# A change to a kernel

A Trainium2 kernel in raw Bass. Each change is traced through the code before it is run; then its result is given, and at the end why.

## The inputs

From the reference program:

~~~python
D_MODEL = 1024
BATCH = 1
SEQ = 256
DEPTH = 1
CHUNK = 64
RET_HEADS = 4
RET_DK = 128
RET_DV = 256
RET_QK_WIDTH = RET_HEADS * RET_DK
RET_V_WIDTH = RET_HEADS * RET_DV
LRU_WIDTH = 1024
LRU_BLOCKS = 4
LRU_BLOCK = LRU_WIDTH // LRU_BLOCKS
LRU_CONV = 4
LRU_C = 8.0
LRU_MIN_RAD = 0.9
LRU_MAX_RAD = 0.999
D_FF = 3 * D_MODEL
FFN_CONV = 3
ROPE_BASE = 10000.0
RMS_EPS = 1e-6
GN_EPS = 1e-6
IN_SIZES = (RET_QK_WIDTH, RET_QK_WIDTH, RET_V_WIDTH, RET_V_WIDTH,
            LRU_WIDTH, LRU_WIDTH, D_MODEL, D_MODEL)
D_IN = sum(IN_SIZES)
SPLIT_POINTS = tuple(sum(IN_SIZES[:i + 1]) for i in range(len(IN_SIZES) - 1))
DEPTH_2 = 2
D_MIX = D_MODEL
GLA_HEADS = 4
GLA_DV = 64
GLA_DK = GLA_DV // 2
GLA_GATE_RANK = 16
GLA_TAU = 16.0
GLA_CHUNK = 64
CONV_CH = D_MIX // 4
CONV_WIDTH = 31
SWA_Q_HEADS = 8
SWA_KV_HEADS = 2
SWA_HEAD_DIM = 64
SWA_WINDOW = 128
SWA_BLOCK = 128
D_FF_2 = 2816
LN_EPS = 1e-5
_drawn_inputs = setup_inputs
def setup_inputs(seed=0):
    out = dict(first_inputs(seed))
    for name, value in second_inputs(seed + 1).items():
        if name != "x":
            out[name + "_2"] = value
    return out
def setup_inputs(seed=0):
    import zlib
    import numpy as np
    out = dict(_drawn_inputs(seed))
    spreads = {}
    factors = {'merge_gate_b': 8.0,
     'ret_gn_w': 4.042,
     'lru_b_r': 52.164,
     'lru_b_i': 29.375,
     'ffn_conv_b': 2.881,
     'conv_ln_b_2': 3.617,
     'lru_conv_b': 3.187,
     'norm2_w': 2.786}
    for name, (base, spread) in spreads.items():
        noise = np.random.default_rng([zlib.crc32(name.encode()), seed]).standard_normal(out[name].shape)
        drawn = base * np.exp(spread * noise) if base else spread * noise
        out[name] = __import__('jax').numpy.asarray(drawn.astype(out[name].dtype))
    for name, factor in factors.items():
        out[name] = (out[name] * factor).astype(out[name].dtype)
    return out
~~~

## The kernel

This version passes the check below. Parts that the changes do not touch are left out, as marked.

~~~python
from contextlib import ExitStack
import numpy as np
import concourse.bass as bass
from concourse import mybir
F32 = mybir.dt.float32
F32R = mybir.dt.float32r
I32 = mybir.dt.int32
U8 = mybir.dt.uint8
ACT = mybir.ActivationFunctionType
ALU = mybir.AluOpType
AX = mybir.AxisListType.X
P = 128
T = 256
TT = T // P
D = 1024
KT = D // P
UC = 256
FT = UC // P
NS = 3
# ... lines 20 to 24 left out
SWH, SWD = 8, 64
GH, GDK, GDV = 4, 32, 64
TAPS = 31
LEV = 8
# ... lines 29 to 43 left out
UL_MIX = NF2 + 12
# ... lines 45 to 51 left out
G1_LRUO = 40
G1_OUT = 44
G1_UP = 48
G1_DOWN = G1_UP + NF1
G1_END = G1_DOWN + 4
GL_DOWN_A = NF2
GL_MIX = NF2 + 4
GL_WOUT = GL_MIX + 9
GL_UP_B = GL_WOUT + 4
GL_DOWN_B = GL_UP_B + NF2
GL = GL_DOWN_B + 4
# ... lines 63 to 69 stand in the diff
(ST_G0, ST_G1, ST_G2, ST_CMEAN, ST_GLA, ST_CVAR, ST_G3, ST_G4, ST_G5, ST_L) = range(10)
BANK_MIX, BANK_WOUT, BANK_UP_B = NF2 % 3, (NF2 + 9) % 3, (NF2 + 13) % 3
VCOL = 128
V1 = {"norm1": 0, "gate_b": 8, "gn": 24, "lconv_w": 32, "lconv_b": 64, "b_r": 72, "b_i": 80, "lam": 88,
      "norm2": 96, "norm_f": 104}
V1B = {"fconv_w": 0, "fconv_b": 72}
VL = {"norm": 0, "conv_w": 48, "conv_b": 110, "ln_g": 112, "ln_b": 114, "gla_g": 116}
def tables():
    t = {}
    a = np.arange(P)
    t["ident"] = np.eye(P)
# ... lines 81 to 89 left out
        after = (a[:, None] > mid[None, :]) & (a[:, None] <= a[None, :])
        before = (a[:, None] > a[None, :]) & (a[:, None] <= mid[None, :])
# ... lines 92 to 105 left out
    names, at, parts = {}, 0, []
# ... lines 107 to 113 left out
def after(eng, s, n, e=0):
# ... lines 115 to 118 left out
def build(nc, io, out):
    with ExitStack() as ctx:
        def sb(name, shape, dt=F32, scope=ctx):
            return scope.enter_context(nc.sbuf_tensor(name, shape, dt))
        def sem(name):
            return ctx.enter_context(nc.semaphore(name))
# ... lines 125 to 127 left out
        a_hi, a_lo = sb("a_hi", [P, KT, T], F32R), sb("a_lo", [P, KT, T], F32R)
# ... lines 129 to 135 left out
        ident, means, headsel = const("ident"), const("means"), const("headsel")
        masks = sb("masks", [P, LEV, P], U8)
        vecs = sb("vecs", [P, 4, VCOL])
        var2, rstd2 = sb("var2", [P, 2]), sb("rstd2", [P, 2])
# ... lines 140 to 160 left out
        v_ret = e4[:, :, :].rearrange("p (t a) n -> p t (a n)", t=TT)
        st_ret = sq[:, :, :].rearrange("p a b -> p (a b)")
        masks_f32 = e7[:, 0:4, :].rearrange("p k n -> p (k n)")
        pos_i, ang_t, ang = e4[:, 0, :].bitcast(I32), e5, e6
        ff = ExitStack()
        h_hi, h_lo = sb("h_hi", [P, NF1, T], F32R, scope=ff), sb("h_lo", [P, NF1, T], F32R, scope=ff)
        th, hb, ab = (sb(n, [P, NS, T], scope=ff) for n in ("th", "hb", "ab"))
        gu = sb("gu", [P, NS, 2, T], scope=ff)
        ff.close()
        m2 = ExitStack()
        ek = sb("ek", [P, 2, TT, LEV, P], scope=m2)
        qg, kg = sb("qg", [P, T], scope=m2), sb("kg", [P, T], scope=m2)
# ... lines 173 to 191 stand in the diff
        raw_loaded = [sem(f"raw_loaded{s}") for s in range(NS)]
        w_hi_ready, w_split, unit_used = sem("w_hi_ready"), sem("w_split"), sem("unit_used")
        rg_done, group_evac = sem("rg_done"), sem("group_evac")
        psm_full, psm_free, ps7_full, ps7_free, stat_full = (sem(n) for n in (
            "psm_full", "psm_free", "ps7_full", "ps7_free", "stat_full"))
        x_loaded, small_loaded, out_ready, out_stored = (sem(n) for n in (
            "x_loaded", "small_loaded", "out_ready", "out_stored"))
        pool_init, dve_chain, act_chain = sem("pool_init"), sem("dve_chain"), sem("act_chain")
        sq_sum, hb_ready = sem("sq_sum"), sem("hb_ready")
        x_ready, sq_ready, var_ready, rstd_ready, normed, a_hi_ready, a_split = (sem(n) for n in (
            "x_ready", "sq_ready", "var_ready", "rstd_ready", "normed", "a_hi_ready", "a_split"))
        mean_ready, var8_ready, rstd8_ready = sem("mean_ready"), sem("var8_ready"), sem("rstd8_ready")
        op_ready, op_hi_ready, op_split = sem("op_ready"), sem("op_hi_ready"), sem("op_split")
        th_ready, h_hi_ready, h_split, tap_ready, conv_done, csq_ready, cube_ready = (sem(n) for n in (
            "th_ready", "h_hi_ready", "h_split", "tap_ready", "conv_done", "csq_ready", "cube_ready"))
        ang_ready, trig_ready, swapped, rot_done, act_gate, lam_arg, lam_exp, lru_conv0, lru_act = (sem(n) for n in (
# ... lines 208 to 215 stand in the diff
            "og_sq", "yc_ready", "yc_sq", "silu_in", "silu_th", "ss_ready", "ss_exp", "p_ready"))
        N_SMALL = 7
        def rows(ap, r0=0, n=KT):
            return ap[r0:r0 + n * P, :].rearrange("(k p) n -> p k n", p=P)
        def pair2(bank):
            return bank.rearrange("p (a b) -> p a b", a=2)
        block = ctx.enter_context(nc.Block())
        @block.sync
        def _(sp):
            def fill(c, e, halves):
                s = c % NS
                if not (isinstance(e, int) and c + NS * e < NS):
                    after(sp, w_split, c - NS + 1, e * NS)
                for dst, src in halves(raw[s]):
                    sp.dma_start(dst, src).then_inc(raw_loaded[s], 16)
# ... lines 231 to 240 left out
            cols = [at + UC * i for at, m in ((0, 2), (512, 2), (1024, 4), (3072, 4), (4096, 4), (2048, 4))
# ... lines 242 to 261 left out
            with sp.Fori(0, 2) as i:
                for j in range(6):
                    src = rows(io["ffn_w_down"][0], KT * P * (j % 3))
                    fill(U1_DOWN + j, i * 2, plain(src[:, :, bass.ds(i * 512 + UC * (j // 3), UC)]))
            def ffn(c, l, f):
                g_rows, u_rows = rows(io["ffn_w_gate_2"][l, f]), rows(io["ffn_w_up_2"][l, f])
                fill(c, 0, pair(g_rows[:, :, 0:P], u_rows[:, :, 0:P]))
                with sp.Fori(0, (NF2 - 1) // 3) as i:
                    for j in range(3):
                        at = bass.ds(i * (3 * P) + (j + 1) * P, P)
                        fill(c + 1 + j, i, pair(g_rows[:, :, at], u_rows[:, :, at]))
                with sp.Fori(0, 2) as i:
                    for j in range(6):
                        n = min(KT, NF2 - KT * (j % 3))
                        src = rows(io["ffn_w_down_2"][l, f], KT * P * (j % 3), n)
                        fill(c + NF2 + j, i * 2, plain(src[:, :, bass.ds(i * 512 + UC * (j // 3), UC)], n))
            for l in range(LAYERS):
# ... lines 279 to 285 left out
                for n in range(2):
                    col = 1296 + P * n
# ... lines 288 to 294 left out
            sp.dma_start(out[0].rearrange("(t p) d -> p t d", p=P),
                         hn[:, :, :].rearrange("p (t a) n -> p t (a n)", t=TT)).then_inc(out_stored, 16)
# ... lines 297 to 346 left out
        def _(act):
# ... lines 348 to 352 left out
            def hi(c, e=0):
                if isinstance(e, int) and c + NS * e >= TOTAL_UNITS:
                    return
                s = c % NS
                queries = sum(q <= c and q % NS == s for q in QUERY_UNITS)
                after(act, raw_loaded[s], 32 * (c // NS + 1 + queries), e * 32)
                if not (isinstance(e, int) and c + NS * e < NS):
                    after(act, unit_used, c - NS + 1, e * NS)
                nc.scalar.activation(w_hi[s][:, :, :], raw[s][:, :, :], ACT.Copy).then_inc(w_hi_ready, 1)
# ... lines 362 to 437 left out
            for n in range(8):
# ... lines 439 to 445 left out
                dst = la if n < 4 else i_gate
                for f in range(2):
                    k = 2 * (n % 4) + f
                    col = 8 * (n // 4) + k
# ... lines 450 to 458 left out
            for n in range(8):
                hi(U1_GATES + n + 2)
                g = G1_GATES + n
                act.wait_ge(unit_used, U1_GATES + n + 1)
                dst = ga if n < 4 else gb
                for f in range(2):
                    k = 2 * (n % 4) + f
                    col = 16 + 8 * (n // 4) + k
                    nc.scalar.activation(dst[:, k, :], stream[g % 3][:, f * T:f * T + T], ACT.Tanh,
                                         bias=half_b[:, col:col + 1], scale=0.5).then_inc(act_gate, 1)
# ... lines 469 to 482 left out
            def hidden_hi(j, e3, ready, before):
                after(act, ready, before + j + 1, e3)
                dst = h_hi[:, j, :] if isinstance(e3, int) else h_hi[:, bass.ds(e3 + j, 1), :].rearrange("p o n -> p (o n)")
                nc.scalar.activation(dst, hb[:, j % 3, :], ACT.Copy).then_inc(h_hi_ready, 1)
            def ff1_step(j, e, e3):
                def col(name, extra):
                    at = V1B[name] + extra + j
                    return vecs[:, 1, at:at + 1] if isinstance(e3, int) else vecs[:, 1, bass.ds(e3 + at, 1)]
                after(act, unit_used, U1_UP + j + 1, e3)
                nc.scalar.activation(cg[:, j % 3, :], stream[j % 3][:, 0:T], ACT.Identity, bias=col("fconv_b", 0),
                                     scale=col("fconv_w", 2 * NF1)).then_inc(tap_ready, 1)
# ... lines 494 to 498 left out
                nc.scalar.activation(cub[:, j % 3, :], cg[:, j % 3, :], ACT.Square).then_inc(csq_ready, 1)
# ... lines 500 to 535 left out
            for l in range(LAYERS):
                c0, g0 = U1_END + UL * l, G1_END + GL * l
                psm0, ps70, st0, op0 = PSM_1 + PSM_L * l, PS7_1 + PS7_L * l, ST_1 + ST_L * l, 7 + 2 * l
# ... lines 539 to 542 left out
                cm, gm = c0 + UL_MIX, g0 + GL_MIX
                def bank(n):
                    return stream[(BANK_MIX + n) % 3]
                def read_out(n, *parts):
                    act.wait_ge(unit_used, cm + n + 1)
                    for dst, src, scale in parts:
                        ins = nc.scalar.activation(dst, src, ACT.Copy, scale=scale)
                    ins.then_inc(group_evac, 1)
# ... lines 551 to 555 left out
                act.wait_ge(ps7_full, ps70 + PS7_Z + 1)
                link(nc.scalar.activation(lg[:, 0, :], ps7[:, 0:T], ACT.Abs))
                nc.scalar.activation(lg[:, 0, :], lg[:, 0, :], ACT.Exp, scale=-1.0).then_inc(ez_ready, 1)
                hi(cm + 4)
                read_out(2, (ca[:, :, :], pair2(bank(2)[:, :]), 0.5))
                hi(cm + 5)
                act.wait_ge(unit_used, cm + 4)
                nc.scalar.activation(th2[:, :, :], pair2(bank(3)[:, :]), ACT.Tanh, scale=0.5).then_inc(group_evac, 1)
                hi(cm + 6)
                act.wait_ge(lev_ready, l + 1)
                for t in range(TT):
                    for m in range(2):
                        ins = nc.scalar.activation(ek[:, 0, t, 4 * m:4 * m + 4, :],
                                                   psm[:, 2 * t + m, :].rearrange("p (n i) -> p n i", n=4), ACT.Exp)
                    ins.then_inc(e_ready, 1)
                read_out(4, (ks[:, :], bank(4)[:, 0:T], 1.0),
                         (vs[:, :, :], bank(4)[:, T:2 * T].rearrange("p (t n) -> p t n", t=TT), 1.0))
                hi(cm + 7)
# ... lines 574 to 581 stand in the diff
                act.wait_ge(ss_ready, l + 1)
                nc.scalar.activation(mx[:, 2, :], mx[:, 2, :], ACT.Exp)
# ... lines 584 to 589 stand in the diff
                act.wait_ge(sums_ready, l + 1)
# ... lines 591 to 610 stand in the diff
                operand_hi(b_hi[:, 2:4, :], hn[:, 2:4, :], op(op0 + 2))
                operand_hi(b_hi[:, 4:8, :].rearrange("p (b f) n -> p b (f n)", b=2), psm[:, 0:2, :], (pv_full, l + 1))
                for n in range(4):
                    hi(cm + 11 + n)
                    bank_squares(cm + 9 + n, stream[(BANK_WOUT + n) % 3], n)
                x_hi(3 * l + 2, 2 + l, 32)
                ffn(c0 + UL_UP_B, g0 + GL_UP_B, (2 * l + 1) * NF2)
        @block.vector
        def _(dve):
            V = nc.vector
            chain = {"n": 0, "e": 0}
            count = {"a_lo": 0, "op_lo": 0}
            def mark(ins):
                chain["n"] += 1
                ins.then_inc(dve_chain, 1)
# ... lines 626 to 635 left out
            def operand_lo(dst, src, hi_part):
                count["op_lo"] += 1
                dve.wait_ge(op_hi_ready, count["op_lo"])
                V.tensor_tensor(dst, src, hi_part.bitcast(F32), ALU.subtract).then_inc(op_split, 1)
            def variance(st):
                dve.wait_ge(stat_full, st + 1)
                V.tensor_scalar(var2[:, :], ps7[:, 0:2], RMS_EPS, None, ALU.add).then_inc(var_ready, 1)
            def inv_rms(st, p7):
                variance(st)
                dve.wait_ge(ps7_full, p7 + 1)
                V.tensor_copy(rb[:, :], ps7[:, T:2 * T]).then_inc(ps7_free, 1)
                dve.wait_ge(ps7_free, p7 + 1)
            def pre_norm(st, p7, group, col):
                inv_rms(st, p7)
                def lo_tile(k):
                    count["a_lo"] += 1
                    dve.wait_ge(a_hi_ready, count["a_lo"])
# ... lines 653 to 661 left out
            def x_lo(k, group, col):
                count["a_lo"] += 1
                dve.wait_ge(a_hi_ready, count["a_lo"])
                V.scalar_tensor_tensor(out=a_lo[:, k, :], in0=x[:, k, :], scalar=vecs[:, group, col + k:col + k + 1],
                                       in1=a_hi[:, k, :].bitcast(F32), op0=ALU.mult, op1=ALU.subtract).then_inc(a_split, 1)
# ... lines 667 to 673 left out
            def post_norm(st, p7, next_gain=None):
                variance(st)
                dve.wait_ge(ps7_full, p7 + 1)
                at = []
                for k in range(KT + 2):
                    if k < KT:
# ... lines 680 to 682 left out
                        else:
                            ins.then_inc(ps7_free, 1)
                    if 1 <= k <= KT:
                        if k < KT:
                            dve.wait_ge(dve_chain, at[k - 1])
                        else:
                            dve.wait_ge(ps7_free, p7 + 1)
# ... lines 690 to 719 left out
            dve.wait_ge(psm_full, PSM_X + 1)
            for n in range(4):
                ins = V.tensor_copy(x[:, 2 * n:2 * n + 2, :], pair2(psm[:, n, :]))
            ins.then_inc(psm_free, 1)
# ... lines 724 to 773 left out
            at = [0] * KT
            for n in range(4):
# ... lines 776 to 787 left out
                if n < 3:
                    tap = 2 - n
                    for k in range(KT):
# ... lines 791 to 794 left out
                        col = V1["lconv_w"] + 8 * tap + k
# ... lines 796 to 803 left out
            def heads(tile, b):
# ... lines 805 to 850 left out
            for n in range(8):
                lo(U1_GATES + n + 2)
                dve.wait_ge(act_gate, 20 + 2 * n + 2)
                dst = (ga if n < 4 else gb)[:, 2 * (n % 4):2 * (n % 4) + 2, :]
# ... lines 855 to 874 left out
            for n in range(4):
# ... lines 876 to 880 left out
                dst = ga[:, 2 * n:2 * n + 2, :]
                V.tensor_tensor(dst, dst, pair2(stream[g % 3][:, :]), ALU.mult).then_inc(group_evac, 1)
            for n in range(4):
# ... lines 884 to 886 left out
                dst, acc = gb[:, 2 * n:2 * n + 2, :], ga[:, 2 * n:2 * n + 2, :]
# ... lines 888 to 893 left out
            for n in range(4):
# ... lines 895 to 897 left out
                dst = x[:, 2 * n:2 * n + 2, :]
# ... lines 899 to 912 left out
            def ff1_step(j, e, e3):
                def col(tap):
                    at = V1B["fconv_w"] + NF1 * tap + j
# ... lines 916 to 918 left out
                bank, c = stream[j % 3], cg[:, j % 3, :]
# ... lines 920 to 946 left out
            for n in range(4):
# ... lines 948 to 950 left out
                dst = x[:, 2 * n:2 * n + 2, :]
# ... lines 952 to 990 left out
            for l in range(LAYERS):
                c0, g0 = U1_END + UL * l, G1_END + GL * l
                psm0, ps70, st0, h0 = PSM_1 + PSM_L * l, PS7_1 + PS7_L * l, ST_1 + ST_L * l, NF1 + 2 * NF2 * l
# ... lines 994 to 1000 left out
                cm, gm = c0 + UL_MIX, g0 + GL_MIX
                def bank(n):
                    return stream[(BANK_MIX + n) % 3]
                conv_at = []
                def conv(steps):
                    for _ in range(steps):
                        n = len(conv_at)
                        tap, f = n // 2, n % 2
                        acc, src, w = yc[tap % 2][:, f, :], up[:, f, tap:tap + T], vec("conv_w", n)
# ... lines 1010 to 1013 left out
                        else:
                            dve.wait_ge(dve_chain, conv_at[n - 4])
                            ins = V.scalar_tensor_tensor(out=acc, in0=src, scalar=w, in1=acc, op0=ALU.mult, op1=ALU.add)
                        conv_at.append(mark(ins))
                def gla_scores(n):
                    t, heads = n // 4, slice(2 * (n % 2), 2 * (n % 2) + 2)
                    dve.wait_ge(zeroed, 2 * l + 1)
                    if n >= 2:
                        dve.wait_ge(psm_free, psm0 + PSM_GLA + n - 1)
                    dve.wait_ge(psm_full, psm0 + PSM_GLA + n + 1)
                    for m in range(4):
                        level = 4 * (n // 2 % 2) + m
                        ins = V.copy_predicated(s_gla[:, t, heads, :], masks[:, level:level + 1, :].broadcast_to([P, 2, P]),
                                                psm[:, heads, m * P:m * P + P])
                        if m < 3:
                            written = mark(ins)
                            conv(1)
                            dve.wait_ge(dve_chain, written)
                    ins.then_inc(psm_free, 1)
                    conv(1)
                def window_scores(b):
                    dve.wait_ge(psm_full, psm0 + PSM_SWA + b + 1)
# ... lines 1036 to 1039 left out
                    ins.then_inc(psm_free, 1)
                lo(cm + 2)
                lo(cm + 3)
                dve.wait_ge(ez_ready, l + 1)
                V.tensor_scalar(lg[:, 1, :], ps7[:, 0:T], 0.0, None, ALU.min).then_inc(ps7_free, 1)
                half_log1p(lg[:, 4, :], lg[:, 2, :], lg[:, 3, :], lg[:, 0, :])
                dve.wait_ge(ps7_free, ps70 + PS7_Z + 1)
                V.scalar_tensor_tensor(out=lg[:, 1, :], in0=lg[:, 4, :], scalar=-2.0, in1=lg[:, 1, :],
                                       op0=ALU.mult, op1=ALU.add).then_inc(glog_ready, 1)
                lo(cm + 4)
                dve.wait_ge(zeroed, 2 * l + 2)
                dve.wait_ge(group_evac, gm + 4)
# ... lines 1052 to 1058 left out
                for t in range(TT):
                    dve.wait_ge(e_ready, TT * l + t + 1)
# ... lines 1061 to 1063 left out
                ins.then_inc(qe_ready, 1)
                window_scores(0)
                conv(4)
                lo(cm + 8)
                conv(6)
                window_scores(1)
                dve.wait_ge(psm_free, psm0 + PSM_SWA + 2)
                V.tensor_reduce(mx[:, 0, 0:8], ss[:, :, 0:T], AX, ALU.max)
                link(V.tensor_reduce(mx[:, 0, 8:16], ss[:, :, T:384], AX, ALU.max))
                link(V.tensor_tensor(mx[:, 1, :], mx[:, 0, :], sinks[:, l, :], ALU.max))
                V.tensor_tensor(mx[:, 2, :], sinks[:, l, :], mx[:, 1, :], ALU.subtract)
# ... lines 1075 to 1081 stand in the diff
                    if n == 5:
                        dve.wait_ge(group_evac, gm + 9)
# ... lines 1084 to 1093 stand in the diff
                dve.wait_ge(ps7_full, ps70 + PS7_PV + 1)
                V.tensor_copy(og[:, :, :], pair2(ps7[:, :])).then_inc(ps7_free, 1)
                def over_tiles2(ap):
                    return ap.rearrange("p (o n) -> p o n", o=1).broadcast_to([P, 2, T])
                dve.wait_ge(conv_full, 2 * l + 1)
                dve.wait_ge(yc_ready, l + 1)
                V.tensor_tensor(yc[0][:, :, :], yc[0][:, :, :], over_tiles2(cbank[:, T:2 * T]), ALU.subtract).then_inc(centred, 1)
                dve.wait_ge(stat_full, st0 + ST_GLA + 1)
                V.tensor_scalar(var8[:, :], ps7[:, 0:8], RMS_EPS, None, ALU.add).then_inc(var8_ready, 1)
                lo(cm + 9)
                dve.wait_ge(stat_full, st0 + ST_CVAR + 1)
                V.tensor_scalar(var2[:, :], cbank[:, 0:2], LN_EPS, None, ALU.add).then_inc(centred_var, 1)
                dve.wait_ge(ps7_full, ps70 + PS7_GBC + 1)
# ... lines 1107 to 1109 left out
                ins.then_inc(ps7_free, 1)
                dve.wait_ge(ps7_free, ps70 + PS7_GBC + 1)
                dve.wait_ge(gate_ready, l + 1)
# ... lines 1113 to 1137 left out
            dve.wait_ge(psm_full, PSM_1 + PSM_L * LAYERS + 1)
# ... lines 1139 to 1142 left out
        def _(pe):
            seen = {"norm": 0}
            def mm(dst, lhs, rhs, start, stop):
                return nc.tensor.matmul(dst, lhs, rhs, start=start, stop=stop, skip_group_check=True)
            def split_unit(c, e=0):
                after(pe, w_split, c + 1, e * NS)
            def feature_major(s, dst, tiles, hi_t, lo_t, first, last, kts=range(KT), ready=None):
                for n, (lhs, at) in enumerate(tiles):
                    for k in kts:
                        if ready and n == 0:
                            ready(k)
                        to = dst[:, at:at + T]
                        begin, end = first and n == 0 and k == kts[0], last and n == len(tiles) - 1 and k == kts[-1]
                        mm(to, lhs(w_hi[s], k), hi_t[:, k, :], begin, False)
                        mm(to, lhs(w_hi[s], k), lo_t[:, k, :], False, False)
                        ins = mm(to, lhs(w_lo[s], k), hi_t[:, k, :], False, end)
                return ins
# ... lines 1160 to 1167 stand in the diff
                        w = slice(col, col + width)
                        mm(to, a_hi[:, k, tok], w_hi[s][:, k, w], begin and t == 0 and k == 0, False)
                        mm(to, a_lo[:, k, tok], w_hi[s][:, k, w], False, False)
                        ins = mm(to, a_hi[:, k, tok], w_lo[s][:, k, w], False, t == TT - 1 and k == KT - 1)
                return ins
            def bank_free(g, e3=0, back=2):
                after(pe, group_evac, g - back, e3)
            def a_ready(n):
                return lambda k: pe.wait_ge(a_split, KT * n + k + 1)
            def mean_squares(p7):
                seen["norm"] += 1
                after(pe, ps7_free, p7)
# ... lines 1180 to 1185 left out
                ins.then_inc(stat_full, 1)
            def inverse_rms():
# ... lines 1188 to 1190 left out
                ins.then_inc(ps7_full, 1)
# ... lines 1192 to 1198 left out
            for k in range(KT):
                for t in range(TT):
                    at = (k % 2) * T + t * P
                    ins = nc.tensor.transpose(psm[:, k // 2, at:at + P], xin[:, t, k * P:k * P + P], ident)
            ins.then_inc(psm_full, 1)
# ... lines 1204 to 1206 left out
            ins.then_inc(ps7_full, 1)
            pe.wait_ge(ps7_free, PS7_VEC + 1)
            mm(ps7[:, 0:LAYERS * 16], ones_row[:, :], sink_row[:, :], True, True).then_inc(ps7_full, 1)
            norm(PS7_N0)
            def project(c, g, bank, hi_t, lo_t, ready=None):
                split_unit(c)
                bank_free(g)
                feature_major(c % NS, bank, BOTH[0:1], hi_t, lo_t, True, False, ready=ready)
                ins = feature_major(c % NS, bank, BOTH[1:2], hi_t, lo_t, False, True)
                ins.then_inc(unit_used, 1)
            for u in range(8):
                if u < 4:
                    project(u, u, stream[u % 3], a_hi, a_lo, a_ready(0) if u == 0 else None)
                else:
                    split_unit(u)
                    bank_free(u)
                    token_major(u % NS, stream[u % 3], 0, UC, 0, True).then_inc(unit_used, 1)
            for u in range(8, 20):
                project(u, u, stream[u % 3], a_hi, a_lo)
                if u == 9:
                    pe.wait_ge(rot_done, 1)
                    pe.wait_ge(psm_free, PSM_SC)
# ... lines 1229 to 1231 left out
                    ins.then_inc(psm_full, 1)
                if u == 11:
                    pe.wait_ge(psm_free, PSM_O)
# ... lines 1235 to 1240 left out
                    ins.then_inc(psm_full, 1)
                if u in (13, 16):
                    pe.wait_ge(psm_free, PSM_O + 1)
                    if u == 16:
                        pe.wait_ge(o_sq, 1)
                    src = o_ret if u == 13 else sq
# ... lines 1247 to 1252 left out
                    ins.then_inc(stat_full, 1)
                if u in (15, 17):
# ... lines 1255 to 1258 left out
                    pe.wait_ge(psm_free, PSM_MEAN if u == 15 else PSM_VAR)
                    src = var8 if u == 15 else rstd8
                    for h in range(HEADS):
                        for t in range(TT):
                            at = (h % 2) * T + t * P
                            ins = mm(psm[:, h // 2, at:at + P], src[:, 4 * t + h:4 * t + h + 1].broadcast_to([P, P]), ident,
                                     h % 2 == 0 and t == 0, h % 2 == 1 and t == 1)
                    ins.then_inc(psm_full, 1)
            pe.wait_ge(op_split, 1)
            for m in range(2):
# ... lines 1269 to 1276 left out
                ins.then_inc(unit_used, 1)
# ... lines 1278 to 1289 left out
            def hidden(c, e, g, e3, bank, ready=None):
# ... lines 1291 to 1294 left out
                ins.then_inc(unit_used, 1)
            def down(c, g, nf, h0):
                with pe.Fori(0, 2) as i:
                    for j in range(6):
# ... lines 1299 to 1307 left out
                        ins.then_inc(unit_used, 1)
# ... lines 1309 to 1315 left out
            def two_units(c, g, banks, hi_t, lo_t, ready):
# ... lines 1317 to 1319 left out
                for k in range(KT):
                    ready(k)
                    for n in range(2):
                        ins = feature_major((c + n) % NS, banks[n], BOTH, hi_t, lo_t, k == 0, k == KT - 1, kts=(k,))
                        if k == KT - 1:
                            ins.then_inc(unit_used, 1)
            def ffn(c, g, bank0, norm_no, h0, p7):
                two_units(c, g, [stream[(bank0 + n) % 3] for n in range(2)], a_hi, a_lo, a_ready(norm_no))
                mean_squares(p7)
                s, bank = (c + 2) % NS, stream[(bank0 + 2) % 3]
# ... lines 1330 to 1333 left out
                feature_major(s, bank, BOTH[1:2], a_hi, a_lo, False, True).then_inc(unit_used, 1)
# ... lines 1335 to 1339 left out
            for l in range(LAYERS):
                c0, g0 = U1_END + UL * l, G1_END + GL * l
                psm0, ps70, st0 = PSM_1 + PSM_L * l, PS7_1 + PS7_L * l, ST_1 + ST_L * l
# ... lines 1343 to 1345 left out
                cm, gm = c0 + UL_MIX, g0 + GL_MIX
                def bank(n):
                    return stream[(BANK_MIX + n) % 3]
                def psm_ready(n):
                    pe.wait_ge(psm_free, psm0 + n)
                def cols(tile, n):
                    return tile[:, n * P:n * P + P]
                split_unit(cm)
                bank_free(gm)
                feature_major(cm % NS, bank(0), BOTH[0:1], a_hi, a_lo, True, True, ready=a_ready(3 + 3 * l)).then_inc(unit_used, 1)
                project(cm + 1, gm + 1, bank(1), a_hi, a_lo)
                pe.wait_ge(group_evac, gm + 1)
                pe.wait_ge(ps7_free, ps70 + PS7_Z)
                for t in range(TT):
                    ins = mm(cols(ps7, t), cols(glr_t[0:17, :], t), w2aug[:, l, :], t == 0, t == 1)
                ins.then_inc(ps7_full, 1)
                project(cm + 2, gm + 2, bank(2), a_hi, a_lo)
                project(cm + 3, gm + 3, bank(3), a_hi, a_lo)
                pe.wait_ge(glog_ready, l + 1)
# ... lines 1365 to 1371 left out
                ins.then_inc(lev_ready, 1)
# ... lines 1373 to 1375 left out
                token_major((cm + 4) % NS, bank(4), P, P, T, False).then_inc(unit_used, 1)
                def head(tile, h):
                    return tile[GDK * h:GDK * h + GDK]
                def gla_scores(n):
                    t = n // 4
                    psm_ready(PSM_GLA + max(n - 1, 0))
                    pe.wait_ge(ke_ready, TT * l + t + 1)
                    for m in range(4):
                        level = 4 * (n // 2 % 2) + m
                        for h in (2 * (n % 2), 2 * (n % 2) + 1):
                            if level < LEV - 1:
                                k_t, q_t = head(ek[:, 1, t, level, :], h), head(qe[:, t, level, :], h)
                            else:
                                k_t, q_t = head(cols(kg, t), h), head(cols(qg, t), h)
                            ins = mm(psm[:, h, m * P:m * P + P], k_t, q_t, m == 0, m == 3)
                    ins.then_inc(psm_full, 1)
                def window_scores(b):
                    psm_ready(PSM_SWA + b)
                    pe.wait_ge(e_ready, TT * (l + 1))
                    pe.wait_ge(group_evac, gm + 6 + b)
                    for n in range(4):
                        half, j = n % 2, 2 * b + n // 2
                        part = slice(SWD * half, SWD * half + SWD)
                        mm(psm[:, n, 0:T], qs[part, j, P:T], ks[part, :], True, False)
                        ins = mm(psm[:, n, T:384], qs[part, j, 0:P], ks[part, 0:P], False, True)
                    ins.then_inc(psm_full, 1)
# ... lines 1402 to 1434 stand in the diff
                    for t in range(TT):
                        for f in range(2):
                            ins = mm(cbank[:, t:t + 1], cols(src[:, f, :], t), means[:, 1:2], t + f == 0, t + f == 2)
                    ins.then_inc(stat_full, 1)
                def conv_broadcast(per):
# ... lines 1440 to 1448 stand in the diff
                    for f in range(2):
# ... lines 1450 to 1463 stand in the diff
                        for h in range(2):
                            at, part = 4 * t + 2 * f + h, slice(GDV * h, GDV * h + GDV)
                            ins = mm(cols(ps7[part, :], TT * f + t), rstd8[:, at:at + 1].broadcast_to([P, GDV]), ident,
                                     f + t == 0, f + t == 2)
# ... lines 1468 to 1485 stand in the diff
                for n in range(2, 4):
                    project(cm + 9 + n, g0 + GL_WOUT + n, stream[(BANK_WOUT + n) % 3], b_hi, b_lo)
                norm(ps70 + PS7_G3)
                ffn(c0 + UL_UP_B, g0 + GL_UP_B, BANK_UP_B, 4 + 3 * l, NF1 + NF2 * (2 * l + 1), ps70 + PS7_G4)
                norm(ps70 + PS7_G5)
            pe.wait_ge(x_ready, KT * (3 * LAYERS + 1))
            pe.wait_ge(psm_free, PSM_1 + PSM_L * LAYERS)
            for t in range(TT):
                for k in range(KT):
                    n = KT * t + k
                    ins = nc.tensor.transpose(psm[:, n // 4, (n % 4) * P:(n % 4) * P + P], x[:, k, t * P:t * P + P], ident)
            ins.then_inc(psm_full, 1)
def kernel(**inputs):
# ... lines 1499 to 1503 left out
    for name, src in (("norm1", "norm1_w"), ("gate_b", "merge_gate_b"), ("gn", "ret_gn_w"), ("lconv_w", "lru_conv_w"),
                      ("lconv_b", "lru_conv_b"), ("b_r", "lru_b_r"), ("b_i", "lru_b_i"), ("lam", "lru_lambda"),
                      ("norm2", "norm2_w"), ("norm_f", "norm_f_w")):
        r = rows(src)
        vec_rows[V1[name]:V1[name] + len(r), 0] = r
    for name, src in (("fconv_w", "ffn_conv_w"), ("fconv_b", "ffn_conv_b")):
# ... lines 1510 to 1512 left out
        for name, src in (("norm", "norm_g_2"), ("conv_w", "conv_w_2"), ("conv_b", "conv_b_2"), ("ln_g", "conv_ln_g_2"),
                          ("ln_b", "conv_ln_b_2"), ("gla_g", "gla_norm_g_2")):
# ... lines 1515 to 1527 left out
    io = {name: nc.dram_tensor(f"in_{name}", a.shape, mybir.dt.from_np(a.dtype), kind="ExternalInput").ap()
# ... lines 1529 to 1533 left out
~~~

## The check

Each version is built for the chip and then run in the instruction-level simulator with its race detector on. The run must end, and the outputs must be finite and agree with the reference within bounds. A version can fail by a data race, a semaphore race, a deadlock, NaN or inf, wrong values, a read of memory that it has not written, or a refusal by the build. The simulator fills memory that was never written with NaN and refuses most reads of bytes that still belong to an earlier tile.

## Change 1, to the kernel above

~~~diff
--- before.py
+++ after.py
@@ -63,7 +63,7 @@
 TOTAL_UNITS = U1_END + LAYERS * UL
 QUERY_UNITS = [U1_END + UL * l + UL_MIX + 5 + n for l in range(LAYERS) for n in range(2)]
 PSM_X, PSM_SC, PSM_O, PSM_MEAN, PSM_VAR, PSM_1 = range(6)
-(PSM_SWA, PSM_GLA, PSM_CROSS, PSM_PT, PSM_L) = (0, 2, 10, 11, 13)
+(PSM_SWA, PSM_GLA, PSM_CROSS, PSM_L) = (0, 2, 10, 11)
 PS7_VEC, PS7_SINK, PS7_N0, PS7_N1, PS7_NF, PS7_1 = range(6)
 (PS7_G0, PS7_G1, PS7_G2, PS7_Z, PS7_PV, PS7_GBC, PS7_G3, PS7_G4, PS7_G5, PS7_L) = range(10)
 ST_N0, ST_RMEAN, ST_RVAR, ST_N1, ST_NF, ST_1 = range(6)
@@ -173,19 +173,19 @@
         vg = sb("vg", [P, TT, 256], scope=m2)
         s_gla = sb("s_gla", [P, TT, GH, P], scope=m2)
         s_cross = sb("s_cross", [P, GH, P], scope=m2)
-        lg = sb("lg", [P, 5, TT * P], scope=m2)
-        qs, ks = sb("qs", [P, 4, T], scope=m2), sb("ks", [P, T], scope=m2)
+        pt = sb("pt", [P, 24, P], scope=m2)
         vs = sb("vs", [P, TT, P], scope=m2)
         ss = sb("ss", [P, SWH, 384], scope=m2)
         mx = sb("mx", [P, 4, 16], scope=m2)
-        ca = sb("ca", [P, 2, T], scope=m2)
         up = sb("up", [P, 2, T + TAPS - 1], scope=m2)
         yc = [sb(f"yc{n}", [P, 2, T], scope=m2) for n in range(2)]
         gr, og, th2, sq2 = (sb(n, [P, 2, T], scope=m2) for n in ("gr", "og", "th2", "sq2"))
         m2.close()
         cg, cub = gu[:, :, 0, :], gu[:, :, 1, :]
         qe = sq[:, :, :].rearrange("p (t a) (b i) -> p t (a b) i", t=TT, b=2)
-        pt = ek[:, :, :, :, :].rearrange("p a t n i -> p (a t n) i")
+        lg, qs, ca, ks = (pt[:, a:a + 2 * n, :].rearrange("p (n b) i -> p n (b i)", b=2)
+                          for a, n in ((0, 5), (10, 4), (18, 2), (22, 1)))
+        ks = ks[:, 0, :]
         stream = [ctx.enter_context(nc.psum_tensor(f"stream{n}", [P, 512], F32)) for n in range(3)]
         psm = ctx.enter_context(nc.psum_tensor("psm", [P, 4, 512], F32))
         ps7 = ctx.enter_context(nc.psum_tensor("ps7", [P, 512], F32))
@@ -208,8 +208,9 @@
             "ang_ready", "trig_ready", "swapped", "rot_done", "act_gate", "lam_arg", "lam_exp", "lru_conv0", "lru_act"))
         o_sq, ge_sq, ge_cube, ge_th, ge_done, v_ready, sqrt_done = (sem(n) for n in (
             "o_sq", "ge_sq", "ge_cube", "ge_th", "ge_done", "v_ready", "sqrt_done"))
-        ez_ready, glog_ready, lev_ready, e_ready, qe_ready, ke_ready, zeroed, gate_ready, sums_ready, pv_full = (sem(n) for n in (
-            "ez_ready", "glog_ready", "lev_ready", "e_ready", "qe_ready", "ke_ready", "zeroed", "gate_ready", "sums_ready", "pv_full"))
+        ez_ready, glog_ready, lev_ready, e_ready, qe_ready, ke_ready, zeroed, gate_ready, sums_ready, pv_full, pt_full, pt_free = (sem(n) for n in (
+            "ez_ready", "glog_ready", "lev_ready", "e_ready", "qe_ready", "ke_ready", "zeroed", "gate_ready", "sums_ready", "pv_full",
+            "pt_full", "pt_free"))
         conv_full, conv_mean, centred, centred_var, conv_rstd = (sem(n) for n in (
             "conv_full", "conv_mean", "centred", "centred_var", "conv_rstd"))
         og_sq, yc_ready, yc_sq, silu_in, silu_th, ss_ready, ss_exp, p_ready = (sem(n) for n in (
@@ -574,8 +575,6 @@
                 for n in range(2):
                     read_out(5 + n, (qs[:, 2 * n:2 * n + 2, :], pair2(bank(5 + n)[:, :]), SWD ** -0.5))
                     hi(cm + 8 + n)
-                read_out(7, (vg[:, :, :], pair2(bank(7)[:, :]), 1.0))
-                hi(cm + 10)
                 def softmax_rows():
                     for n in range(2 * SWH):
                         yield n, ss[:, n, 0:T] if n < SWH else ss[:, n - SWH, T:384]
@@ -584,6 +583,8 @@
                 for n, scores in softmax_rows():
                     ins = nc.scalar.activation(scores, scores, ACT.Exp, bias=mx[:, 3, n:n + 1], accum_out=mx[:, 0, n:n + 1])
                 ins.then_inc(ss_exp, 1)
+                read_out(7, (vg[:, :, :], pair2(bank(7)[:, :]), 1.0))
+                hi(cm + 10)
                 act.wait_ge(unit_used, cm + 9)
                 nc.scalar.activation(sq2[:, :, :], pair2(bank(8)[:, :]), ACT.Tanh, scale=0.5)
                 read_out(8, (gr[:, :, :], pair2(bank(8)[:, :]), 1.0))
@@ -591,20 +592,16 @@
                 for n, scores in softmax_rows():
                     ins = nc.scalar.activation(scores, scores, ACT.Identity, scale=mx[:, 3, n:n + 1])
                 ins.then_inc(p_ready, 1)
+                for r in range(2):
+                    act.wait_ge(pt_full, 2 * l + r + 1)
+                    for m in range(3):
+                        at = 12 * r + 4 * m
+                        ins = nc.scalar.activation(pt[:, at:at + 4, :], stream[m].rearrange("p (n i) -> p n i", n=4), ACT.Copy)
+                    ins.then_inc(pt_free, 1)
                 act.wait_ge(ps7_free, ps70 + PS7_PV + 1)
                 nc.scalar.activation(sq2[:, :, :], og[:, :, :], ACT.Square).then_inc(og_sq, 1)
-                def transposed(b, banks):
-                    act.wait_ge(psm_full, psm0 + PSM_PT + b + 1)
-                    for m in range(banks):
-                        at = 16 * b + 4 * m
-                        ins = nc.scalar.activation(pt[:, at:at + 4, :], psm[:, m, :].rearrange("p (n i) -> p n i", n=4),
-                                                   ACT.Copy)
-                    ins.then_inc(psm_free, 1)
-                transposed(0, 4)
                 act.wait_ge(centred, l + 1)
-                act.wait_ge(stat_full, st0 + ST_GLA + 1)
-                nc.scalar.activation(sq2[:, :, :], yc[0][:, :, :], ACT.Square).then_inc(yc_sq, 1)
-                transposed(1, 2)
+                nc.scalar.activation(th2[:, :, :], yc[0][:, :, :], ACT.Square).then_inc(yc_sq, 1)
                 operand_hi(b_hi[:, 0:2, :], hn[:, 0:2, :], op(op0 + 1))
                 act.wait_ge(silu_in, l + 1)
                 nc.scalar.activation(th2[:, :, :], yc[0][:, :, :], ACT.Tanh).then_inc(silu_th, 1)
@@ -1075,7 +1072,7 @@
                 V.tensor_scalar(mx[:, 3, :], mx[:, 1, :], -1.0, None, ALU.mult).then_inc(ss_ready, 1)
                 for n in range(8):
                     gla_scores(n)
-                    if n == 4:
+                    if n == 2:
                         dve.wait_ge(ss_exp, l + 1)
                         link(V.tensor_tensor(mx[:, 0, :], mx[:, 0, :], mx[:, 2, :], ALU.add))
                         V.reciprocal(mx[:, 3, :], mx[:, 0, :]).then_inc(sums_ready, 1)
@@ -1084,10 +1081,10 @@
                         V.scalar_tensor_tensor(out=gr[:, :, :], in0=sq2[:, :, :], scalar=1.0, in1=gr[:, :, :],
                                                op0=ALU.add, op1=ALU.mult).then_inc(gate_ready, 1)
                 conv(2 * TAPS - len(conv_at))
+                dve.wait_ge(dve_chain, conv_at[-1])
+                V.tensor_tensor(yc[0][:, :, :], yc[0][:, :, :], yc[1][:, :, :], ALU.add).then_inc(yc_ready, 1)
                 dve.wait_ge(psm_full, psm0 + PSM_CROSS + 1)
                 V.tensor_copy(s_cross[:, :, :], psm[:, :, 0:P]).then_inc(psm_free, 1)
-                dve.wait_ge(dve_chain, conv_at[-1])
-                V.tensor_tensor(yc[0][:, :, :], yc[0][:, :, :], yc[1][:, :, :], ALU.add).then_inc(yc_ready, 1)
                 cbank = stream[(BANK_WOUT + 2) % 3]
                 dve.wait_ge(stat_full, st0 + ST_CMEAN + 1)
                 V.tensor_copy(var2[:, :], cbank[:, 0:2]).then_inc(conv_mean, 1)
@@ -1160,8 +1157,8 @@
             def block_cols(f):
                 return lambda w, k: w[:, k, f * P:f * P + P]
             BOTH = [(block_cols(0), 0), (block_cols(1), T)]
-            def token_major(s, dst, col, width, at, begin):
-                for t in range(TT):
+            def token_major(s, dst, col, width, at, begin, tiles=range(TT)):
+                for t in tiles:
                     to = dst[:, at + t * width:at + t * width + width]
                     tok = slice(t * P, t * P + P)
                     for k in range(KT):
@@ -1402,33 +1399,38 @@
                 for n in range(2):
                     project(cm + 5 + n, gm + 5 + n, bank(5 + n), a_hi, a_lo)
                     window_scores(n)
+                def probabilities(r):
+                    for n in range(12 * r, 12 * r + 12):
+                        src = cols(ss[:, n // 2, 0:T], n % 2) if n < 2 * SWH else ss[:, n - 2 * SWH, T:384]
+                        ins = nc.tensor.transpose(cols(stream[n // 4 % 3], n % 4), src, ident)
+                    ins.then_inc(pt_full, 1)
+                s = (cm + 7) % NS
                 split_unit(cm + 7)
                 bank_free(gm + 7)
-                token_major((cm + 7) % NS, bank(7), 0, 256, 0, True).then_inc(unit_used, 1)
+                token_major(s, bank(7), 0, 256, 0, True, (0,))
                 pe.wait_ge(qe_ready, l + 1)
-                for n in range(2):
-                    gla_scores(n)
-                project(cm + 8, gm + 8, bank(8), a_hi, a_lo)
-                for n in range(2, 8):
-                    gla_scores(n)
+                gla_scores(0)
+                gla_scores(1)
+                token_major(s, bank(7), 0, 256, 0, True, (1,)).then_inc(unit_used, 1)
+                gla_scores(2)
+                s = (cm + 8) % NS
+                split_unit(cm + 8)
+                bank_free(gm + 8)
+                feature_major(s, bank(8), BOTH[0:1], a_hi, a_lo, True, False)
+                gla_scores(3)
+                gla_scores(4)
+                feature_major(s, bank(8), BOTH[1:2], a_hi, a_lo, False, True).then_inc(unit_used, 1)
+                gla_scores(5)
+                gla_scores(6)
+                pe.wait_ge(group_evac, gm + 9)
+                pe.wait_ge(p_ready, l + 1)
+                probabilities(0)
+                gla_scores(7)
+                pe.wait_ge(pt_free, 2 * l + 1)
+                probabilities(1)
                 psm_ready(PSM_CROSS)
                 for h in range(GH):
                     ins = mm(psm[:, h, 0:P], head(ek[:, 1, 0, LEV - 1, :], h), head(qe[:, 1, LEV - 1, :], h), True, True)
-                ins.then_inc(psm_full, 1)
-                psm_ready(PSM_CROSS + 1)
-                pe.wait_ge(group_evac, gm + 8)
-                pe.wait_ge(ps7_free, ps70 + PS7_PV)
-                for h in range(GH):
-                    part, f = slice(GDV * (h % 2), GDV * (h % 2) + GDV), h // 2
-                    v = slice(GDV * h, GDV * h + GDV)
-                    mm(ps7[part, f * T:f * T + P], vg[:, 0, v], s_gla[:, 0, h, :], f == 0, False)
-                    mm(ps7[part, f * T + P:f * T + T], vg[:, 1, v], s_gla[:, 1, h, :], False, False)
-                    ins = mm(ps7[part, f * T + P:f * T + T], vg[:, 0, v], s_cross[:, h, :], False, f == 1)
-                ins.then_inc(ps7_full, 1)
-                pe.wait_ge(p_ready, l + 1)
-                psm_ready(PSM_PT)
-                for n in range(16):
-                    ins = nc.tensor.transpose(cols(psm[:, n // 4, :], n % 4), cols(ss[:, n // 2, 0:T], n % 2), ident)
                 ins.then_inc(psm_full, 1)
                 cbank = stream[(BANK_WOUT + 2) % 3]
                 def conv_stat(src):
@@ -1440,9 +1442,20 @@
                     for t in range(TT):
                         ins = mm(cols(cbank, TT + t), per[:, t:t + 1].broadcast_to([P, P]), ident, t == 0, t == 1)
                     ins.then_inc(conv_full, 1)
-                pe.wait_ge(group_evac, gm + 9)
+                pe.wait_ge(pt_free, 2 * l + 2)
                 pe.wait_ge(yc_ready, l + 1)
                 conv_stat(yc[0])
+                psm_ready(PSM_CROSS + 1)
+                pe.wait_ge(ps7_free, ps70 + PS7_PV)
+                for h in range(GH):
+                    part, f = slice(GDV * (h % 2), GDV * (h % 2) + GDV), h // 2
+                    v = slice(GDV * h, GDV * h + GDV)
+                    mm(ps7[part, f * T:f * T + P], vg[:, 0, v], s_gla[:, 0, h, :], f == 0, False)
+                    mm(ps7[part, f * T + P:f * T + T], vg[:, 1, v], s_gla[:, 1, h, :], False, False)
+                    ins = mm(ps7[part, f * T + P:f * T + T], vg[:, 0, v], s_cross[:, h, :], False, f == 1)
+                ins.then_inc(ps7_full, 1)
+                pe.wait_ge(conv_mean, l + 1)
+                conv_broadcast(var2)
                 pe.wait_ge(og_sq, l + 1)
                 pe.wait_ge(ps7_free, ps70 + PS7_GBC)
                 for t in range(TT):
@@ -1450,14 +1463,21 @@
                         at = 4 * t + 2 * f
                         ins = mm(ps7[:, at:at + 2], cols(sq2[:, f, :], t), headsel, at == 0, at == 6)
                 ins.then_inc(stat_full, 1)
-                pe.wait_ge(conv_mean, l + 1)
-                conv_broadcast(var2)
-                psm_ready(PSM_PT + 1)
-                for n in range(8):
-                    ins = nc.tensor.transpose(cols(psm[:, n // 4, :], n % 4), ss[:, n, T:384], ident)
-                ins.then_inc(psm_full, 1)
+                def window_out(heads):
+                    for h in heads:
+                        f, part = h // 2, slice(SWD * (h % 2), SWD * (h % 2) + SWD)
+                        half, j = h // 4, h % 4
+                        slot = 4 * (j // 2) + 2 * (j % 2) + half
+                        at = (f % 2) * T
+                        v = slice(SWD * half, SWD * half + SWD)
+                        mm(psm[part, f // 2, at:at + P], vs[:, 0, v], pt[:, 16 + slot, :], f % 2 == 0, False)
+                        for t in range(TT):
+                            ins = mm(psm[part, f // 2, at + P:at + T], vs[:, t, v], pt[:, 2 * slot + t, :], False,
+                                     f % 2 == 1 and t == 1)
+                    return ins
+                window_out(range(4))
                 pe.wait_ge(yc_sq, l + 1)
-                conv_stat(sq2)
+                conv_stat(th2)
                 pe.wait_ge(rstd8_ready, l + 2)
                 for f in range(2):
                     for t in range(TT):
@@ -1468,18 +1488,7 @@
                 ins.then_inc(ps7_full, 1)
                 pe.wait_ge(conv_rstd, l + 1)
                 conv_broadcast(rstd2)
-                psm_ready(PSM_PT + 2)
-                for h in range(SWH):
-                    f, part = h // 2, slice(SWD * (h % 2), SWD * (h % 2) + SWD)
-                    half, j = h // 4, h % 4
-                    slot = 4 * (j // 2) + 2 * (j % 2) + half
-                    at = (f % 2) * T
-                    v = slice(SWD * half, SWD * half + SWD)
-                    mm(psm[part, f // 2, at:at + P], vs[:, 0, v], pt[:, 16 + slot, :], f % 2 == 0, False)
-                    for t in range(TT):
-                        ins = mm(psm[part, f // 2, at + P:at + T], vs[:, t, v], pt[:, 2 * slot + t, :], False,
-                                 f % 2 == 1 and t == 1)
-                ins.then_inc(pv_full, 1)
+                window_out(range(4, SWH)).then_inc(pv_full, 1)
                 def branch_ready(k):
                     pe.wait_ge(op_split, 7 + 3 * l + min(k // 2 + 1, 3))
                 two_units(cm + 9, g0 + GL_WOUT, [stream[(BANK_WOUT + n) % 3] for n in range(2)], b_hi, b_lo, branch_ready)
~~~

### Trace

1. Hunks in order.
 - Constants: PSM_PT goes, and PSM_L falls from 13 to 11.
 - Buffers: a new `pt` [P,24,P] replaces separate `lg`, `qs`, `ks`, `ca`, which become views of it. `pt` no longer aliases `ek`.
 - Semaphores: `pt_full` and `pt_free` are added.
 - ACT: `read_out(7)` and `hi(cm + 10)` move behind the softmax exps. The evacuation of transposes moves from psm to the three stream banks. The conv square goes to `th2`, and the ST_GLA wait goes.
 - DVE: the sums move from n==4 to n==2, and `yc_ready` comes before the cross copy.
 - PE: `token_major` gets `tiles`. Units cm+7 and cm+8 are interleaved with GLA scores, `probabilities(r)` is added, PV and the conv statistics are reordered, and `window_out` is split in two.

2. Space and views. Old: lg 5·256·4=5120, qs 4096, ks 1024, ca 2048, in all 12288 bytes. New: 24·128·4=12288. The m2 total is unchanged. Views: lg is blocks 0–9, qs 10–17, ca 18–21, ks 22–23. They are disjoint and end at 24. `(b i)` merges adjacent 128-element blocks, giving rows of 256. `ks[:, 0, :]` is [P,256], as `ks[part, :]` needs. Only vs, ss and mx shift, by 2048 bytes; up and later buffers keep their offsets.

3. Does a `pt` write overtake a reader of the views? ACT writes `pt` after `act.wait_ge(pt_full, 2 * l + r + 1)`. PE increments pt_full behind both window_scores calls, the last printed readers of qs and ks. Matmuls complete in program order by the Trainium skill's TensorE page. The lg work precedes lev_ready and window_scores. The readers of ca fall in left-out lines 1052-1058 or near them. The conv input `up` has to exist before `conv(4)`, but those lines are not printed; PE's `pe.wait_ge(qe_ready, l + 1)` orders DVE's work up to that point before pt_full. Nothing printed reads ca later.

4. Next layer: ACT writes lg[:, 0] after ps7_full of PS7_Z, raised by PE long after window_out. The previous layer's pt reads are therefore complete. ca and qs writes follow unit_used, also from PE.

5. psm counts. Per layer psm_full: 2 windows + 8 GLA + 1 cross = 11. psm_free: 2+8+1 = 11. This matches PSM_L, and the final `pe.wait_ge(psm_free, PSM_1 + PSM_L * LAYERS)` is met. Windows use offsets 0 and 1; GLA n needs 2+max(n-1,0); cross needs 10; PV needs 11.

6. Stream banks. BANK_MIX=22%3=1, so bank(6)=stream[1], bank(7)=stream[2], bank(8)=stream[0]. bank_free(gm+7) needs gm+5, the evacuation of bank(4), also stream[2]. bank_free(gm+8) needs gm+6, bank(5), also stream[0]. Before `probabilities(0)` PE waits `group_evac, gm + 9`, which includes bank(8), the last. All three banks are free.

7. Split unit. `token_major(..., True, (0,))` starts at t=0,k=0. The second call has t=1, so `begin and t == 0` is false and stop falls at t=1,k=7. Only psm banks are written between, so no start flag clears stream[2]'s bits. The cm+8 split is the body of `project`, with start only on the first half. Each unit increments unit_used once.

8. Transpose indices. r=0: n 0..11 go to streams 0,1,2. r=1: n//4=3,4,5, again 0,1,2. ACT copies stream[m] to 12r+4m..+3, so n lands in pt[n]. n=0..15 is (n//2, n%2), read as `pt[:, 2 * slot + t, :]`. n=16..23 is row n-16 of ss, read as `pt[:, 16 + slot, :]`. Middle case n=13: stream[0], slot 1, to pt[13] = head row 6, tile 1. This is correct. Round 1 overwrites the streams after `pt_free, 2 * l + 1`, set by the last ACT copy of round 0; ACT is strict FIFO. The source is fp32 PSUM, legal for ACT.
 `stream[m].rearrange` is called on the tensor handle, while other lines slice first. The language's description of access patterns shows `tensor.rearrange(...)`, which supports it, with some residual doubt.

9. Is there a cycle? DVE at n==2 waits ss_exp. ACT reaches it after ss_ready alone, with read_out(7) now behind it. PE gives gla 0,1,2 without needing ACT beyond earlier work. ACT read_out(7) needs unit_used cm+8, given after gla_scores(1), which needs psm_free psm0+2 and ke_ready. hi(cm+10) needs unit_used cm+8, then cm+9, which PE gives after gla_scores(4); that needs gla 2 freed, which DVE does before its ss_exp wait. gla_scores(5) needs gla 3, and gla_scores(6) needs gla 4; DVE frees both before its n==5 wait on gm+9. sums_ready comes at n==2, so p_ready can be reached. gla_scores(7) needs gla 5, freed before the n==5 wait. The cross needs psm0+10, all GLA frees.

10. After the loops. DVE raises yc_ready and then waits for the cross. PE emits the cross before waiting yc_ready, so either arrival order works. PE runs conv_stat, stat CMEAN; DVE copies s_cross (psm0+11), then var2, raising conv_mean. PE does PV, then broadcast; DVE takes PV to og, then conv_full 2l+1, then centred. ps7 order remains Z, PV, GBC, and stat order remains CMEAN, GLA, CVAR.

11. cbank=stream[(1+2)%3]=stream[0]. The first conv_stat waits `pt_free, 2 * l + 2`, so ACT has left that bank. The broadcast follows conv_mean, after DVE's read. The second conv_stat waits yc_sq, which follows centred, after DVE's read of columns 256–511. No two engines share the bank unordered.

12. Is `th2` safe? Its old use with ca feeds `up` and precedes yc_ready on DVE, hence centred. Tanh rewrites it after silu_in. Lines 1113-1137 are left out, but the printed DVE wait `stat_full, st0 + ST_CVAR + 1` comes earlier on that queue, after PE's conv_stat(th2). sq2 is no longer rewritten there, so the removed ST_GLA wait protected nothing left.

13. PV inputs: vg is under gm+9; s_gla and s_cross under psm0+11; ps7 under PS7_PV. window_out(range(4)) writes psm bank 0, heads 4–7 bank 1. Start is on even f per 64-partition half, so h=2,3 overwrite columns whose bits are clear. psm was freed by psm0+11, pt is covered by pt_free 2l+2. pv_full comes with the last head, in PE order.

14. WOUT: two_units writes streams 1 and 2, and its group_evac counts do not cover the transposes. PE had already passed pt_free 2l+2, so this closes. `ek` is no longer overwritten, so PE's cross reads need no guard from ACT.

15. No fault was found. The riskiest access is ACT's `pt` write over the qs, ks and ca bytes, closed by pt_full behind window_scores and qe_ready. Residual risk lies in unseen readers of ca or lg and in the rearrange on a bare handle. The forecast is a pass.

Verdict before the run: it passes the check (chance of passing: 83 in 100).

### Result

The version passed the check.

## Why change 1 passed

A near version failed with a data race:

~~~text
RaceCondition: Single-core race (core 0)
READ(ek) without proper synchronization with prior op WRITE(ek) which is Activation instruction #475, but this READ is only synchronized with Activation instructions through #472.
Prior Instruction I-2016 : ACT Activation out=[dt.float32@ek_set+2560:[[4096, 128], [1, 512]]] in=[dt.float32@stream2_set:[[512, 128], [1, 512]], 0, 1, 0] func=ActivationFunctionType.Copy  update:S[pt_free]++1
[cut]
~~~

From that version to this one:

~~~diff
--- before.py
+++ after.py
@@ -174,10 +174,8 @@
         s_gla = sb("s_gla", [P, TT, GH, P], scope=m2)
         s_cross = sb("s_cross", [P, GH, P], scope=m2)
-        lg = sb("lg", [P, 5, TT * P], scope=m2)
-        qs, ks = sb("qs", [P, 4, T], scope=m2), sb("ks", [P, T], scope=m2)
+        pt = sb("pt", [P, 24, P], scope=m2)
         vs = sb("vs", [P, TT, P], scope=m2)
         ss = sb("ss", [P, SWH, 384], scope=m2)
         mx = sb("mx", [P, 4, 16], scope=m2)
-        ca = sb("ca", [P, 2, T], scope=m2)
         up = sb("up", [P, 2, T + TAPS - 1], scope=m2)
         yc = [sb(f"yc{n}", [P, 2, T], scope=m2) for n in range(2)]
@@ -186,5 +184,7 @@
         cg, cub = gu[:, :, 0, :], gu[:, :, 1, :]
         qe = sq[:, :, :].rearrange("p (t a) (b i) -> p t (a b) i", t=TT, b=2)
-        pt = ek[:, :, :, :, :].rearrange("p a t n i -> p (a t n) i")
+        lg, qs, ca, ks = (pt[:, a:a + 2 * n, :].rearrange("p (n b) i -> p n (b i)", b=2)
+                          for a, n in ((0, 5), (10, 4), (18, 2), (22, 1)))
+        ks = ks[:, 0, :]
         stream = [ctx.enter_context(nc.psum_tensor(f"stream{n}", [P, 512], F32)) for n in range(3)]
         psm = ctx.enter_context(nc.psum_tensor("psm", [P, 4, 512], F32))
~~~

The change moves the probability transposes ahead of the cross product. PE issues `probabilities(1)` and then, after `psm_ready(PSM_CROSS)` alone, reads `head(ek[:, 1, 0, LEV - 1, :], h)`, with no wait on the second `pt_free`. ACT may copy the round into `pt` at that very time.

This is safe because of `pt = sb("pt", [P, 24, P], scope=m2)`: the copies no longer touch `ek`. The bytes come from `lg`, `qs`, `ca` and `ks`. The printed readers of `qs` and `ks` are PE's `window_scores`, issued before the transposes that raise `pt_full`.

The near version kept `pt` as a view of `ek`. Its message names the ACT write at `ek_set+2560`. 2560/128 is block 20, so this is round 1, m=2, `pt[:, 20:24, :]`, from `stream2`. `ek[:, 1, 0, 7, :]` is block 16+7=23, inside that range. The part of the message shown does not name the reading instruction, but the code leaves only the cross matmul. A round is three ACT copies, so #473 to #475 are round 1 and #472 is the last copy of round 0: the reader stands behind `pe.wait_ge(pt_free, 2 * l + 1)`. `gla_scores(7)` stands before that wait and reads `ek` only in blocks 28 to 30.

In the kernel before the change, PE issued the cross before any transpose, and ACT waited for `psm_full, psm0 + PSM_PT + b + 1` before writing `pt`. The deciding rule is the message's: a read must be ordered with the prior write of the same bytes.

On a chip. No chip run of this version is shown, and a pass in the simulator leaves that open.

The trace in hindsight. The forecast was right. Step 14 holds the deciding fact, in one sentence: "`ek` is no longer overwritten, so PE's cross reads need no guard from ACT". It gives no block numbers; they are round 1's blocks 12 to 23 against the cross's block 23. Steps 2 to 4 close the new overlap with the `lg`, `qs`, `ca` and `ks` views.

Recounted: 12288 bytes, 11 `psm_full` and 11 `psm_free` per layer, banks 2 and 0 for units 7 and 8.

Step 3 rested on left-out lines for the readers of `ca`, and step 12 for `th2` as well. The pass settles these for the simulator, and also step 8's doubt over `stream[m].rearrange`.

To carry over. When a change issues the producers of an aliased buffer before the last reads of the buffer it shares bytes with, compute the block ranges of the write and of each later read, and check that they are disjoint or ordered by a wait.
